# A change to a kernel

A Trainium2 kernel in raw Bass. Each change is traced through the code before it is run; then its result is given, and at the end why.

## The inputs

From the reference program:

~~~python
D_MODEL = 1024
BATCH = 1
SEQ = 256
DEPTH = 1
HEAD_DIM = 64
NSA_HEADS = 8
NSA_GROUPS = 2
NSA_REP = NSA_HEADS // NSA_GROUPS
CMP_BLOCK = 32
CMP_STRIDE = 16
CMP_HIDDEN = 256
SEL_BLOCK = 64
SEL_TOPK = 16
NSA_WINDOW = 512
NSA_QBLOCK = 128
SWA_HEADS = 8
SWA_KV_HEADS = 2
SWA_REP = SWA_HEADS // SWA_KV_HEADS
SWA_WINDOW = 128
SWA_QBLOCK = 128
D_FF = 4 * D_MODEL
NUM_BUCKETS = 32
MAX_DISTANCE = 1024
N_BIAS_HEADS = NSA_HEADS + SWA_HEADS
RMS_EPS = 1e-6
NSA_Q_DIM = NSA_HEADS * HEAD_DIM
NSA_KV_DIM = NSA_GROUPS * HEAD_DIM
SWA_Q_DIM = SWA_HEADS * HEAD_DIM
SWA_KV_DIM = SWA_KV_HEADS * HEAD_DIM
IN_SIZES = (NSA_Q_DIM,) + (NSA_KV_DIM,) * 6 + (3 * NSA_HEADS, SWA_Q_DIM, SWA_KV_DIM, SWA_KV_DIM, D_MODEL, D_MODEL)
IN_DIM = int(sum(IN_SIZES))
IN_OFFSETS = tuple(int(o) for o in np.cumsum(IN_SIZES)[:-1])
EPS = 1e-6
POOL_WINDOWS = (2, 4, 8, 16)
POOL_GROUPS = 4
POOL_WIDTH = D_MODEL // 2
POOL_GROUP_DIM = POOL_WIDTH // POOL_GROUPS
DN_HEADS = 8
CONV_WIDTH = 4
def setup_inputs(seed=0):
    out = dict(first_inputs(seed))
    for name, value in second_inputs(seed + 1).items():
        if name != "x":
            out[name + "_2"] = value
    return out
def setup_inputs(seed=0):
    import zlib
    import numpy as np
    out = dict(_drawn_inputs(seed))
    spreads = {}
    factors = {'attn_sinks': 6.288, 'dn_norm_w_2': 4.043, 'ffn_norm_w_2': 2.957}
    for name, (base, spread) in spreads.items():
        noise = np.random.default_rng([zlib.crc32(name.encode()), seed]).standard_normal(out[name].shape)
        drawn = base * np.exp(spread * noise) if base else spread * noise
        out[name] = jnp.asarray(drawn.astype(out[name].dtype))
    for name, factor in factors.items():
        out[name] = (out[name] * factor).astype(out[name].dtype)
    return out
~~~

## The kernel

This version passes the check below. Parts that the changes do not touch are left out, as marked.

~~~python
import math
import numpy as np
import concourse.bass as bass
from concourse import mybir
from concourse.alu_op_type import AluOpType as ALU
F32 = mybir.dt.float32
F32R = mybir.dt.float32r
U32 = mybir.dt.uint32
ACT = mybir.ActivationFunctionType
AX = mybir.AxisListType.X
P = 128
SEQ = 256
TT = SEQ // P
D = 1024
KC = D // P
HEADS = 8
HD = 64
CMP_BLOCK, CMP_STRIDE = 32, 16
N_CMP = (SEQ - CMP_BLOCK) // CMP_STRIDE + 1
D_FF = 4 * D
EPS = 1e-6
# ... lines 22 to 25 left out
CHUNK = 64
N_CHUNKS = SEQ // CHUNK
LEVELS = 6
UNITS = TT * HEADS
N_KEYS = 128
TOPK = 16
# ... lines 32 to 110 left out
def build(nc, x, consts, params, gains, weights, keys_in, expert_down, expert_up, out):
    offset = {}
    def sb(name, shape, dt=F32):
# ... lines 114 to 116 left out
        return nc.alloc_sbuf_tensor_at(name, shape, F32R, offset=offset[under] + 4 * lo)
# ... lines 118 to 120 left out
    h_tok = sb("residual", [P, TT, D])
    uT = sb("normed_T", [P, KC, SEQ])
    gain_bc = sb("gain_rows", [P, 2, D])
    stat = sb("norm_stats", [P, 3, 8, 16])
    WORK = 30240
    work = sb("work", [P, WORK])
    small = sb("small", [P, 384])
    psum = nc.alloc_psum_tensor("psum", [P, 8, 512], F32)
    bias_dram = nc.dram_tensor("bias_rows_dram", [2, HEADS, P, BIAS_ROW], F32)
    def C(name):
        lo, n = CONST[name]
        return cst[:, lo:lo + n]
# ... lines 133 to 135 left out
    def view(tensor, lo, *dims):
        n = int(np.prod(dims))
        names = [f"d{i}" for i in range(len(dims))]
        v = tensor[:, lo:lo + n]
        if len(dims) == 1:
            return v
        return v.rearrange(f"p ({' '.join(names)}) -> p {' '.join(names)}",
                           **{a: s for a, s in zip(names[1:], dims[1:])})
# ... lines 144 to 171 left out
    branch_out = view(work, 24576, TT, D)
    normed = view(work, 26624, TT, D)
# ... lines 174 to 181 left out
    sq_junk = work[:, 28672:28672 + 1024]
# ... lines 183 to 209 left out
    normed2 = view(work, 12384, TT, D)
    xn = view(work, 0, TT, D)
    q_peer = view(work, 2048, 16, SEQ)
    key_scores = view(work, 6144, UNITS, 2, N_KEYS)
# ... lines 214 to 220 stand in the diff
    cand = view(work, routing + 256, 16, 16)
    cand_left = view(work, routing + 512, 256)
# ... lines 223 to 264 left out
    def S(name):
        if name not in sems:
            sems[name] = nc.alloc_semaphore(name)
        return sems[name]
    bank_full = [nc.alloc_semaphore(f"bank{b}_full") for b in range(8)]
    bank_free = [nc.alloc_semaphore(f"bank{b}_free") for b in range(8)]
# ... lines 271 to 276 left out
    def full(eng, name, bank=0):
        b, n = filled[name, bank]
        eng.wait_ge(bank_full[b], n)
        return psum[:, b, :]
    def freeing(eng):
        def free(ins, name, bank=0):
            b, n = filled[name, bank]
            ins.then_inc(bank_free[b], 1)
            eng.wait_ge(bank_free[b], n)
        return free
    signalled = {}
    def landed(eng, name):
        signalled[name] = signalled.get(name, 0) + 1
        eng.wait_ge(S(name), signalled[name])
# ... lines 291 to 296 stand in the diff
    def half_views(h):
        n, name, cut = SPLIT_SLABS[h // 2]
        kcs = 4 if name == "mlp_out" else KC
        hi = w_hi[HI_PLACES[h]][:, :].rearrange("p (k n) -> p k n", k=KC if cut == "features" else kcs // 2)
        loaded, low = (t[:, n % RING, :].rearrange("p (k n) -> p k n", k=kcs) for t in (ring, w_lo))
        if cut == "features":
            part = slice((h % 2) * 256, (h % 2) * 256 + 256)
            return loaded[:, :, part], low[:, :, part], hi
        part = slice((h % 2) * kcs // 2, (h % 2 + 1) * kcs // 2)
        return loaded[:, part, :], low[:, part, :], hi
    def half_read(eng, h):
        n, name, cut = SPLIT_SLABS[h // 2]
        if name == "mlp_out":
            eng.wait_ge(S("mlp_out_half_read"), h - HIDDEN_HALF + 1)
# ... lines 311 to 315 left out
    with block as block:
        @block.tensor
        def _(pe):
            next_bank = [0]
            slab_n = [0]
            def open_bank(name, i=0):
                b = next_bank[0]
                next_bank[0] = (b + 1) % 8
                if fills[b]:
                    pe.wait_ge(bank_free[b], fills[b])
                fills[b] += 1
                filled[name, i] = (b, fills[b])
                return psum[:, b, :]
            def close_bank(ins, name, i=0):
                ins.then_inc(bank_full[filled[name, i][0]], 1)
# ... lines 331 to 335 left out
            def slab_read(name, i=0):
                slab_last.append(filled[name, i])
# ... lines 338 to 352 stand in the diff
                for i in range(n_banks):
                    ps = open_bank(name, i)
# ... lines 355 to 358 left out
                    close_bank(ins, name, i)
                slab_read(name, n_banks - 1)
# ... lines 361 to 374 left out
            def split_features(name, groups=4):
                for i in range(2):
# ... lines 377 to 383 left out
                    close_bank(ins, name, i)
                slab_read(name, 1)
            def split_rows(name, src_hi, src_lo, width, bank=0):
                banks = [open_bank(name, bank + t) for t in range(TT)]
                for part in range(2):
                    hi, lo = take_half()
                    for t in range(TT):
                        tok = slice(t * P, (t + 1) * P)
                        for k in range(KC // 2):
                            c = part * KC // 2 + k
                            ins = three(banks[t][:, 0:width], src_hi[:, c, tok], src_lo[:, c, tok], hi[:, k, 0:width], lo[:, k, 0:width],
                                        c == 0, c == KC - 1)
                        if part:
# ... lines 397 to 404 stand in the diff
            pe.wait_ge(S("more_constants_loaded"), 16)
            pe.wait_ge(S("parameters_loaded"), 16)
            buckets = C("buckets").rearrange("p (a m) -> p a m", a=2)
            for table in range(2):
                for h in range(HEADS):
                    ps = open_bank(f"bias{table}", h)
                    col = table * HEADS + h
                    close_bank(mm(ps[:, 0:BIAS_ROW], PR("rel_bias")[0:33, col:col + 1].to_broadcast([33, P]),
# ... lines 413 to 415 left out
            def att_scores(n):
                br, t = ATT[n]
                width = (t + 1) * P
# ... lines 419 to 539 left out
            def token_major_out(name, src, ready, count):
                pe.wait_ge(ready, count)
                for half in range(2):
                    w = take_slab().rearrange("p (k n) -> p k n", k=KC)
                    for t in range(TT):
                        ps = open_bank(name, half * TT + t)
                        for k in range(KC):
                            ins = mm(ps[:, :], src[:, k, t * P:(t + 1) * P], w[:, k, :], k == 0, k == KC - 1)
                        close_bank(ins, name, half * TT + t)
                    slab_read(name, half * TT + TT - 1)
# ... lines 550 to 557 stand in the diff
                split_features(f"mlp_in{s}")
            for t in range(TT):
                for half in range(2):
                    open_bank("mlp_out", 2 * t + half)
# ... lines 562 to 571 stand in the diff
                            ins = three(psum[:, b, :], hidden_hi[:, f, tok], hidden_lo[:, f, tok], hi[:, k, cols], lo[:, k, cols],
                                        f == 0, f == 31)
                            if f == 31:
                                close_bank(ins, "mlp_out", 2 * t + half)
                if j < 15:
                    ins.then_inc(S("mlp_out_half_read"), 1)
                    if j % 2:
# ... lines 579 to 586 stand in the diff
                pe.wait_ge(S("squares_ready"), s + 1)
                for i in range(2):
                    ps = open_bank(f"ssq{s}", i)
                    for a in range(2):
                        ins = mm(ps[:, a * SEQ:(a + 1) * SEQ], C("ones"), square_buf[:, s % 2, 2 * i + a, :])
                    close_bank(ins, f"ssq{s}", i)
            for s in range(6):
                feature_major(f"qkv{s}", uT, KC)
                if s == 0:
                    ps = open_bank("beta_a")
# ... lines 597 to 692 left out
            for c in range(N_CHUNKS):
                t, r = c // 2, (c % 2) * CHUNK
                rows = slice(r, r + CHUNK)
                cols = slice(t * P + r, t * P + r + CHUNK)
# ... lines 697 to 724 left out
            for i in range(4):
                ps = open_bank("dn_T", i)
# ... lines 727 to 730 left out
                close_bank(ins, "dn_T", i)
            for i in range(4):
                drained(pe, "dn_T", i)
# ... lines 734 to 741 stand in the diff
                feature_major(f"query{s}", uT, KC)
                if s == 0:
# ... lines 744 to 746 left out
                for t in range(TT):
                    ps = open_bank(f"key_scores{s}", t)
# ... lines 749 to 751 left out
                    close_bank(ins, f"key_scores{s}", t)
# ... lines 753 to 755 left out
            def up_step(n, t, first=False, last=False):
                for i in range(TOPK):
                    s = i % UP_ROWS
                    pe.wait_ge(S("diag_ready"), n * TOPK + i + 1)
                    pe.wait_ge(up_in[s], 16 * ((n * TOPK + i) // UP_ROWS + 1))
                    for half in range(2):
                        ins = mm(psum[:, filled["y", 2 * t + half][0], :], diags[:, i % DIAGS, :], up_rows[s][:, half * 512:(half + 1) * 512],
                                 first and i == 0, last and i == TOPK - 1)
                    ins.then_inc(S("up_used"), 1)
            for n in range(UNITS):
                up_step(n, n % 2, first=n < TT, last=n >= UNITS - TT)
        @block.vector
        def _(dve):
            free = freeing(dve)
            chained = [0]
            V = nc.vector
            def settle(ins):
# ... lines 773 to 796 stand in the diff
                    ps = full(dve, name, i)
                    free(V.tensor_tensor(uT[:, 2 * i:2 * i + 2, :], ps.rearrange("p (a n) -> p a n", a=2),
                                         bc(g[:, 2 * i:2 * i + 2], [P, 2, SEQ], 2), ALU.mult), name, i)
            def drain_T_low(name, gain):
                g = PR(gain)
# ... lines 802 to 807 left out
                                                      in1=u_hi[:, c, :].bitcast(F32), op0=ALU.mult, op1=ALU.subtract)
                    free(last, name, i)
# ... lines 810 to 817 stand in the diff
                ps = full(dve, "mix_T", i)
                for a in range(2):
                    c = 2 * i + a
                    last = V.tensor_scalar(u_hi[:, c, :], ps[:, a * SEQ:(a + 1) * SEQ], g_mix[:, c:c + 1], None, ALU.mult)
                settle(last)
# ... lines 823 to 826 left out
                free(last, "mix_T", i)
            def att_softmax(n):
                br, t = ATT[n]
                width = (t + 1) * P
# ... lines 831 to 846 left out
            def att_combine(n):
# ... lines 848 to 858 left out
                dst = o_swa[:, t, :] if br == 2 else (o_nsa[:, t, :] if br == 0 else o_tmp)
# ... lines 860 to 864 left out
            def drain_cmp_in():
                for kv in range(2):
                    ps = full(dve, "cmp_kv", kv).rearrange("p (g m c l) -> p g m c l", g=2, c=8, l=2)
                    for lp in range(2):
                        rows = slice(lp * HD, (lp + 1) * HD)
                        for a in range(2):
                            for g in range(2):
                                dst = cmp_in[rows, kv, a * 8:(a + 1) * 8, g * 16:g * 16 + N_CMP]
# ... lines 873 to 928 left out
            for t in range(TT):
# ... lines 930 to 933 left out
                V.tensor_tensor(o_nsa[:, t, :], o_nsa[:, t, :], o_tmp, ALU.add).then_inc(S("o_nsa_ready"), 1)
# ... lines 935 to 943 left out
            for i in range(4):
# ... lines 945 to 947 left out
                c = slice(2 * i, 2 * i + 2)
                settle(V.tensor_tensor(mixed_T[:, c, :], mixed_T[:, c, :], gate_a[:, c, :], ALU.add))
                settle(V.tensor_copy(mixed_hi[:, c, :], mixed_T[:, c, :]))
# ... lines 951 to 970 stand in the diff
                    f = 4 * s + 2 * i
                    drained(dve, f"mlp_in{s}", i)
                    hid = hidden[:, f:f + 2, :]
                    settle(V.tensor_tensor(hid, hid, hid, ALU.mult))
                    settle(V.tensor_copy(hidden_hi[:, f:f + 2, :], hid))
# ... lines 976 to 984 stand in the diff
            def conv(s):
                for i in range(2):
                    drained(dve, f"qkv{s}", i)
                for j in range(CONV_TAPS):
                    for a in range(4):
                        c = 4 * s + a
                        src = pre[:, c, j:j + SEQ]
                        if j == 0:
                            last = V.tensor_scalar(post[:, c, :], src, cw[:, c, 0:1], None, ALU.mult)
                        else:
                            last = V.scalar_tensor_tensor(out=post[:, c, :], in0=src, scalar=cw[:, c, j:j + 1], in1=post[:, c, :],
                                                          op0=ALU.mult, op1=ALU.add)
# ... lines 997 to 1129 left out
            for n in range(2):
                u = slice(8 * n, 8 * n + 8)
                sq = X[:, u, :]
                settle(V.tensor_tensor(sq, o_tok[:, u, :], o_tok[:, u, :], ALU.mult))
                settle(V.reduce_sum(stat[:, 0, 5, 8 * n:8 * n + 8], sq, AX))
            V.tensor_scalar(stat[:, 1, 5, :], stat[:, 0, 5, :], 1.0 / P, EPS, ALU.mult, ALU.add).then_inc(S("variance_ready"), 1)
            landed(dve, "variance_ready")
            for i in range(4):
                if i == 0:
                    drained(dve, "gate2_a0", 1)
# ... lines 1140 to 1146 stand in the diff
            drained(dve, "z0", 1)
            drained(dve, "z1", 1)
# ... lines 1149 to 1154 left out
            for i in range(4):
# ... lines 1156 to 1159 left out
                last = V.tensor_tensor(mixed2_T[:, 2 * i:2 * i + 2, :], mixed2_T[:, 2 * i:2 * i + 2, :], gate_b2[:, 2 * i:2 * i + 2, :], ALU.add)
            last.then_inc(S("mixed2_ready"), 1)
            landed(dve, "mixed2_ready")
            for half in range(2):
                for t in range(TT):
                    i = half * TT + t
                    ps = full(dve, "mix_out", i)
                    hcol = h_tok[:, t, half * 512:(half + 1) * 512]
# ... lines 1168 to 1175 stand in the diff
                    chain(V.max(top_v[:, half, 0:8], values))
                    chain(V.match_replace(left[:, half, :], top_v[:, half, 0:8], values, -3e38))
                    chain(V.max(top_v[:, half, 8:16], left[:, half, :]))
                    V.max_index(top_i[:, half, 0:8], top_v[:, half, 0:8], values)
                    chain(V.max_index(top_i[:, half, 8:16], top_v[:, half, 8:16], left[:, half, :]))
                V.tensor_copy(top_f, top_i)
                chain(V.tensor_tensor(cand, bc(top_v[:, 0, :], [P, 16, 16], 2), bc(top_v[:, 1, :], [P, 16, 16], 1), ALU.add))
# ... lines 1183 to 1201 left out
            class Chain:
                def __init__(self, sem, base):
                    self.sem, self.base, self.n = sem, base, 0
                def __call__(self, ins):
                    self.n += 1
                    ins.then_inc(self.sem, 1)
                    dve.wait_ge(self.sem, self.base + self.n)
# ... lines 1209 to 1215 left out
            def do_dots(n):
                t, par = n % TT, n % UNIT_BUFS
                for i in range(TOPK):
                    s = i % DOWN_ROWS
                    dve.wait_ge(down_in[s], 16 * ((n * TOPK + i) // DOWN_ROWS + 1))
                    if i >= 1:
                        dve.wait_ge(S("dots_done"), n * TOPK + i)
                    V.tensor_tensor_reduce(out=dot_junk, in0=xn[:, t, :], in1=down_rows[:, s, :], scale=1.0, scalar=0.0,
                                           op0=ALU.mult, op1=ALU.add, accum_out=dots[:, par, i:i + 1]).then_inc(S("dots_done"), 1)
                    landed(dve, "dots_done")
            def do_coefs(n):
# ... lines 1227 to 1232 left out
                if n >= UNIT_BUFS:
                    dve.wait_ge(S("diag_ready"), (n - UNIT_BUFS + 1) * TOPK)
# ... lines 1235 to 1237 left out
            for n in range(UNITS):
                if n + 1 < UNITS:
# ... lines 1240 to 1253 stand in the diff
            A = nc.scalar
            def copy(out_, in_, scale=1.0):
                return A.activation(out_, in_, ACT.Copy, scale=scale)
# ... lines 1257 to 1259 left out
            def weight_high(h):
# ... lines 1261 to 1266 left out
                copy(high, loaded).then_inc(S("weight_hi_ready"), 1)
            def drain_T_high(name, gain):
# ... lines 1269 to 1279 left out
            scale = float(HD) ** -0.5
# ... lines 1281 to 1300 left out
            for t in range(TT):
                ps = full(act, "v_att", t)
                A.activation(nsa_gate[:, t, :, :].rearrange("p h b -> p (h b)"), ps[:, 384:408], ACT.Sigmoid).then_inc(S("nsa_gate_ready"), 1)
# ... lines 1304 to 1307 left out
            def att_exp(n):
                br, t = ATT[n]
                width = (t + 1) * P
# ... lines 1311 to 1322 left out
            def drain_gate(name, dst, s, func=ACT.Sigmoid):
# ... lines 1324 to 1358 left out
            for kv in range(2):
                act.wait_ge(S("cmp_pre_ready"), kv + 1)
                a = cmp_act[:, kv, :, :].rearrange("p a b -> p (a b)")
                A.activation(a, a, ACT.Gelu_apprx_tanh).then_inc(S("cmp_act_ready"), 1)
# ... lines 1363 to 1368 left out
            A.activation(a, a, ACT.Exp).then_inc(S("cmp_exp_ready"), 1)
            landed(act, "cmp_exp_ready")
            for i in range(2):
                ps = full(act, "o_swa_T", i)
                free(copy(o_swa_T[:, 2 * i:2 * i + 2, :].rearrange("p a n -> p (a n)"), ps), "o_swa_T", i)
            ps = full(act, "cmp_pT")
            free(copy(cmp_pT.rearrange("p t n -> p (t n)"), ps[:, 0:256]), "cmp_pT")
            weight_high(18)
            weight_high(19)
            for i in range(2):
                ps = full(act, "o_nsa_T", i)
                free(copy(o_nsa_T[:, 2 * i:2 * i + 2, :].rearrange("p a n -> p (a n)"), ps), "o_nsa_T", i)
            weight_high(20)
            weight_high(21)
# ... lines 1383 to 1393 stand in the diff
                ps = full(act, f"mlp_in{j // 2}", j % 2)
                free(A.activation(hidden[:, 2 * j:2 * j + 2, :].rearrange("p a n -> p (a n)"), ps, ACT.Relu), f"mlp_in{j // 2}", j % 2)
                weight_high(MLP_HALF + 3 + j)
            for h in range(HIDDEN_HALF + 3, SPLIT_HALVES):
# ... lines 1398 to 1406 stand in the diff
                    c = 4 * s + 2 * i
                    free(copy(pre[:, c:c + 2, 3:3 + SEQ], ps.rearrange("p (a n) -> p a n", a=2)), f"qkv{s}", i)
            def silu(s):
                act.wait_ge(S("conv_ready"), s + 1)
                a = post[:, 4 * s:4 * s + 4, :].rearrange("p a n -> p (a n)")
                A.activation(a, a, ACT.Silu).then_inc(S("silu_ready"), 1)
# ... lines 1413 to 1428 left out
            A.activation(a_exp, a_abs, ACT.Exp).then_inc(S("a_exp_done"), 1)
# ... lines 1430 to 1432 left out
            A.activation(a_ln, a_exp, ACT.Ln, bias=1.0).then_inc(S("softplus_ready"), 1)
# ... lines 1434 to 1455 left out
            A.activation(k_dec, k_dec, ACT.Exp).then_inc(S("e_factors_ready"), 1)
            landed(act, "e_factors_ready")
            full(act, "pool", 1)
            for G in range(4):
                ps = full(act, "decay_rows", G)
                A.activation(eR[:, 4 * G:4 * G + 4, :].rearrange("p a n -> p (a n)"), ps, ACT.Exp).then_inc(S("decay_rows_copied"), 1)
# ... lines 1462 to 1466 left out
                A.activation(a, a, ACT.Exp).then_inc(S("decay_ready"), 1)
# ... lines 1468 to 1482 left out
            for G in range(4):
                u = slice(4 * G, 4 * G + 4)
                ps = full(act, "u", G)
                free(copy(v_tok[:, u, :].rearrange("p a n -> p (a n)"), ps), "u", G)
                ps = full(act, "wT", G)
                free(copy(XT[:, u, :].rearrange("p a n -> p (a n)"), ps), "wT", G)
            drain_gate("gate2_b1", gate_b2, 1)
            for c in range(N_CHUNKS):
                t, r = c // 2, (c % 2) * CHUNK
                rows = slice(r, r + CHUNK)
                for hg in range(2):
# ... lines 1494 to 1499 stand in the diff
            scores_by_head = key_scores.rearrange("p (h t) a n -> p h t (a n)", t=TT)
            def drain_query(s):
                for i in range(2):
                    ps = full(act, f"query{s}", i)
                    free(copy(q_peer[:, 4 * s + 2 * i:4 * s + 2 * i + 2, :].rearrange("p a n -> p (a n)"), ps), f"query{s}", i)
                for t in range(TT):
                    ps = full(act, f"key_scores{s}", t)
                    free(copy(scores_by_head[:, 2 * s:2 * s + 2, t, :], ps.rearrange("p (h n) -> p h n", h=2)), f"key_scores{s}", t)
            def gate_exp(n):
                par = n % UNIT_BUFS
                act.wait_ge(S("routed"), n + 1)
                A.activation(gate_e[:, par, :], gate_e[:, par, :], ACT.Exp, accum_out=gate_s[:, par, 0:1]).then_inc(S("gate_exp_ready"), 1)
                landed(act, "gate_exp_ready")
            def gelu(n):
                par = n % UNIT_BUFS
                act.wait_ge(S("dots_done"), (n + 1) * TOPK)
                A.activation(acts[:, par, :], dots[:, par, :], ACT.Gelu).then_inc(S("gelu_ready"), 1)
                landed(act, "gelu_ready")
            def diagonals(n):
                par = n % UNIT_BUFS
                act.wait_ge(S("coef_ready"), n + 1)
                for i in range(TOPK):
                    if n or i >= DIAGS:
                        act.wait_ge(S("up_used"), n * TOPK + i - DIAGS + 1)
                    A.activation(diags[:, i % DIAGS, :], C("ident"), ACT.Copy, scale=coef[:, par, i:i + 1]).then_inc(S("diag_ready"), 1)
# ... lines 1525 to 1532 left out
            for n in range(UNITS):
                if n + 2 < UNITS:
                    gate_exp(n + 2)
                if n + 1 < UNITS:
                    gelu(n + 1)
                diagonals(n)
        @block.gpsimd
# ... lines 1540 to 1550 stand in the diff
                loaded, low, high = half_views(h)
                G_.tensor_tensor(low, loaded, high.bitcast(F32), ALU.subtract).then_inc(S("weight_lo_ready"), 1)
                landed(pool, "weight_lo_ready")
# ... lines 1554 to 1565 stand in the diff
                    full(pool, f"ssq{s - 2}", 1)
                a = post[:, 4 * s:4 * s + 4, :]
                G_.tensor_tensor(square_buf[:, s % 2, :, :], a, a, ALU.mult).then_inc(S("squares_ready"), 1)
                landed(pool, "squares_ready")
            for G in range(4):
                t, h0 = G // 2, (G % 2) * 4
                u = slice(4 * G, 4 * G + 4)
                pool.wait_ge(S("decay_ready"), G + 1)
                G_.tensor_tensor(Dm[:, u, :], Dm[:, u, :], bc(C("strict_neg"), [P, 4, P], 1), ALU.mult).then_inc(S("strict_done"), 1)
                landed(pool, "strict_done")
                pool.wait_ge(S("strict_done"), G + 1)
                G_.tensor_tensor(Dm[:, u, :], Dm[:, u, :], bc(beta[:, t, h0:h0 + 4], [P, 4, P], 2), ALU.mult)
                G_.tensor_tensor(DTm[:, u, :], DTm[:, u, :], bc(C("tri"), [P, 4, P], 1), ALU.mult).then_inc(S("masked_decay_ready"), 1)
                landed(pool, "masked_decay_ready")
            levels = C("levels").rearrange("p (k n) -> p k n", k=LEVELS)
            for k in range(LEVELS):
                for G in range(4):
# ... lines 1583 to 1589 left out
                        else:
                            full(pool, f"P{k2}", G2)
# ... lines 1592 to 1599 stand in the diff
            def down(n, i):
                if i == 0:
                    pool.wait_ge(S("routed"), n + 1)
                if n or i >= DOWN_ROWS:
                    pool.wait_ge(S("dots_done"), n * TOPK + i - DOWN_ROWS + 1)
                gather(expert_down, down_rows[:, i % DOWN_ROWS, :], expert[:, n % UNIT_BUFS, i:i + 1], down_in[i % DOWN_ROWS])
            def up(n, i):
                if n or i >= UP_ROWS:
                    pool.wait_ge(S("up_used"), n * TOPK + i - UP_ROWS + 1)
                gather(expert_up, up_rows[i % UP_ROWS], expert[:, n % UNIT_BUFS, i:i + 1], up_in[i % UP_ROWS])
            for n in range(AHEAD):
                for i in range(TOPK):
                    down(n, i)
            for n in range(UNITS):
                for i in range(TOPK):
                    if (n, i) == (0, 4):
                        full(pool, "key_scores3", 1)
# ... lines 1617 to 1623 stand in the diff
            for n in range(N_SLABS):
                if n == N_SLABS - 2:
                    b, v = filled["mix_out", 3]
                    sp.wait_ge(bank_full[b], v)
                    sp.dma_start(keys, keys_in.rearrange("p (a n) -> p a n", n=N_KEYS)).then_inc(S("keys_loaded"), 16)
                if n >= RING:
                    b, v = slab_last[n - RING]
                    if b == "mlp":
                        sp.wait_ge(S("mlp_out_half_read"), v)
                    else:
                        sp.wait_ge(bank_full[b], v)
                sp.dma_start(ring[:, n % RING, :], weights[n]).then_inc(slab_in[n % RING], 16)
# ... lines 1636 to 1646 stand in the diff
    def slab(w, k=KC):
        w = np.pad(w, ((0, 0), (0, SLAB // k - w.shape[1])))
# ... lines 1649 to 1668 left out
    cols = [k0, k0 + 512, q0, q0 + 512, v0, v0 + 512, 0, z0, z0 + 512, ga0, ga0 + 512, gb0, gb0 + 512]
# ... lines 1670 to 1717 left out
~~~

## The check

Each version is built for the chip and then run in the instruction-level simulator with its race detector on. The run must end, and the outputs must be finite and agree with the reference within bounds. A version can fail by a data race, a semaphore race, a deadlock, NaN or inf, wrong values, a read of memory that it has not written, or a refusal by the build. The simulator fills memory that was never written with NaN and refuses most reads of bytes that still belong to an earlier tile.

## Change 1, to the kernel above

~~~diff
--- before.py
+++ after.py
@@ -214,7 +214,7 @@
     up_rows = [view(work, 10240 + s * D, D) for s in range(4)] + [view(work, 2048 + s * D, D) for s in range(4)]
     keys = view(work, 14336, 16, N_KEYS)
     dot_junk = view(work, 16384, D)
-    normed3 = view(work, 2048, TT, D)
+    result = view(work, 20480, TT, D)
     routing = 17408
     down_rows = view(work, 20480, DOWN_ROWS, D)
     left = view(work, routing, 2, N_KEYS)
@@ -291,6 +291,10 @@
     def drained(eng, name, bank=0):
         b, n = filled[name, bank]
         eng.wait_ge(bank_free[b], n)
+    RSTDS = [(0, None), (1, 0), (1, 1), (2, 0), (2, 1), (3, 0), (3, 1), (4, 0), (4, 1), (5, None), (6, 0), (6, 1), (7, 0), (7, 1)]
+    SQUARES = {(1, 0): 3, (1, 1): 4, (2, 0): 5, (2, 1): 6, (3, 0): 8, (3, 1): 10, (4, 0): 11, (4, 1): 12, (6, 0): 15, (6, 1): 16}
+    def rstd_done(eng, n, t=None):
+        eng.wait_ge(S("rstd_ready"), RSTDS.index((n, t)) + 1)
     ATT = ((0, 1), (1, 1), (2, 1), (0, 0), (1, 0), (2, 0))
     def att_banks(t):
         return 4 if t else 2
@@ -338,15 +342,18 @@
             def mm(o, l, r, start=True, stop=True):
                 return nc.tensor.matmul(o, l, r, start=start, stop=stop)
             ident = C("ident")
-            def transposes(name, src, n_banks=4):
-                for i in range(n_banks):
-                    ps = open_bank(name, i)
-                    for a in range(2):
-                        for t in range(TT):
+            def transposes(name, src, n_banks=4, norm=None):
+                banks = [open_bank(name, i) for i in range(n_banks)]
+                for t in range(TT):
+                    if norm is not None:
+                        pe.wait_ge(S("normed_ready"), TT * norm + t + 1)
+                    for i in range(n_banks):
+                        for a in range(2):
                             c = 2 * i + a
-                            ins = nc.tensor.transpose(ps[:, a * SEQ + t * P:a * SEQ + (t + 1) * P],
+                            ins = nc.tensor.transpose(banks[i][:, a * SEQ + t * P:a * SEQ + (t + 1) * P],
                                                       src[:, t, c * P:(c + 1) * P], ident)
-                    close_bank(ins, name, i)
+                        if t == TT - 1:
+                            close_bank(ins, name, i)
             def feature_major(name, moving, kcs, groups=4, last=True):
                 w = take_slab().rearrange("p (k n) -> p k n", k=kcs)
                 n_banks = (groups + 1) // 2
@@ -397,8 +404,7 @@
                             close_bank(ins, name, bank + t)
                 slab_read(name, bank + 1)
             pe.wait_ge(S("constants_loaded"), 16)
-            pe.wait_ge(S("normed_ready"), 1)
-            transposes("mix_T", normed)
+            transposes("mix_T", normed, norm=0)
             for i in range(4):
                 drained(pe, "mix_T", i)
             split_features("q_nsa")
@@ -550,8 +556,7 @@
             pe.wait_ge(S("mixed_ready"), 1)
             for half in range(2):
                 split_rows("w_out", mixed_hi, mixed_lo, 512, half * TT)
-            pe.wait_ge(S("normed_ready"), 2)
-            transposes("mlp_T", normed)
+            transposes("mlp_T", normed, norm=1)
             for i in range(4):
                 drained(pe, "mlp_T", i)
             for s in range(8):
@@ -562,10 +567,10 @@
             for j in range(16):
                 hi, lo = take_half()
                 pe.wait_ge(S("hidden_ready"), j + 1)
-                for k in range(2):
-                    f = 2 * j + k
-                    for t in range(TT):
-                        tok = slice(t * P, (t + 1) * P)
+                for t in range(TT):
+                    tok = slice(t * P, (t + 1) * P)
+                    for k in range(2):
+                        f = 2 * j + k
                         for half in range(2):
                             b = filled["mlp_out", 2 * t + half][0]
                             cols = slice(half * 512, (half + 1) * 512)
@@ -579,8 +584,7 @@
                         slab_last.append(("mlp", j + 1))
                 else:
                     slab_read("mlp_out", 3)
-            pe.wait_ge(S("normed_ready"), 3)
-            transposes("mix2_T", normed2)
+            transposes("mix2_T", normed2, norm=2)
             for i in range(4):
                 drained(pe, "mix2_T", i)
             def square_sums(s):
@@ -734,8 +738,7 @@
             feature_major("dn_up0", dn_T, KC)
             feature_major("dn_up1", dn_T, KC)
             token_major_out("mix_out", mixed2_T, S("mixed2_ready"), 1)
-            pe.wait_ge(S("normed_ready"), 4)
-            transposes("ffn_T", xn)
+            transposes("ffn_T", xn, norm=3)
             for i in range(4):
                 drained(pe, "ffn_T", i)
             for s in range(4):
@@ -773,24 +776,31 @@
                 chained[0] += 1
                 ins.then_inc(S("vector_chain"), 1)
                 dve.wait_ge(S("vector_chain"), chained[0])
-            def normalise(n, width, src, dst, gain=None):
-                for t in range(TT):
-                    last = V.tensor_tensor_reduce(out=sq_scratch(n), in0=src[:, t, :], in1=src[:, t, :], scale=1.0, scalar=0.0,
-                                                  op0=ALU.mult, op1=ALU.add, accum_out=stat[:, 0, n, t:t + 1])
-                    settle(last)
-                V.tensor_scalar(stat[:, 1, n, 0:TT], stat[:, 0, n, 0:TT], 1.0 / width, EPS, ALU.mult, ALU.add)\
-                    .then_inc(S("variance_ready"), 1)
+            def mean_squares(n, src, tiles, scratch):
+                for t in tiles:
+                    settle(V.tensor_tensor_reduce(out=scratch, in0=src[:, t, :], in1=src[:, t, :], scale=1.0, scalar=0.0,
+                                                  op0=ALU.mult, op1=ALU.add, accum_out=stat[:, 0, n, t:t + 1]))
+                cols = slice(tiles[0], tiles[-1] + 1)
+                V.tensor_scalar(stat[:, 1, n, cols], stat[:, 0, n, cols], 1.0 / D, EPS, ALU.mult, ALU.add).then_inc(S("variance_ready"), 1)
                 landed(dve, "variance_ready")
-                dve.wait_ge(S("rstd_ready"), n + 1)
-                for t in range(TT):
-                    r = stat[:, 2, n, t:t + 1]
-                    if gain is None:
-                        last = V.tensor_scalar(dst[:, t, :], src[:, t, :], r, None, ALU.mult)
-                    else:
-                        last = V.scalar_tensor_tensor(out=dst[:, t, :], in0=src[:, t, :], scalar=r, in1=gain, op0=ALU.mult, op1=ALU.mult)
-                return last
-            def sq_scratch(n):
-                return dot_junk if n >= 6 else (work[:, 28256:29280] if n == 4 else sq_junk)
+            def scaled(n, t, src, dst, gain=None, sem="normed_ready"):
+                r = stat[:, 2, n, t:t + 1]
+                if gain is None:
+                    ins = V.tensor_scalar(dst[:, t, :], src[:, t, :], r, None, ALU.mult)
+                else:
+                    ins = V.scalar_tensor_tensor(out=dst[:, t, :], in0=src[:, t, :], scalar=r, in1=gain, op0=ALU.mult, op1=ALU.mult)
+                ins.then_inc(S(sem), 1)
+                landed(dve, sem)
+            def branch_gain(name, bank, t, half, gain):
+                cols = slice(half * 512, (half + 1) * 512)
+                ps = full(dve, name, bank)
+                settle(V.tensor_tensor(branch_out[:, t, cols], ps, gain[:, cols], ALU.mult))
+            def add_branch(n, name, banks, t):
+                rstd_done(dve, n, t)
+                for half in range(2):
+                    cols = slice(half * 512, (half + 1) * 512)
+                    free(V.scalar_tensor_tensor(out=h_tok[:, t, cols], in0=branch_out[:, t, cols], scalar=stat[:, 2, n, t:t + 1],
+                                                in1=h_tok[:, t, cols], op0=ALU.mult, op1=ALU.add), name, banks[half])
             def drain_T(name, gain):
                 g = PR(gain)
                 for i in range(4):
@@ -810,8 +820,10 @@
             V.memset(cmp_act.rearrange("p a b c -> p (a b c)"), 0.0).then_inc(S("cmp_act_zero"), 1)
             landed(dve, "cmp_act_zero")
             dve.wait_ge(S("x_loaded"), 16)
-            normalise(0, D, h_tok, normed).then_inc(S("normed_ready"), 1)
-            landed(dve, "normed_ready")
+            mean_squares(0, h_tok, range(TT), sq_junk)
+            rstd_done(dve, 0)
+            for t in range(TT):
+                scaled(0, t, h_tok, normed)
             dve.wait_ge(S("parameters_loaded"), 16)
             g_mix = PR("g_mix")
             for i in range(4):
@@ -951,20 +963,15 @@
                 last = V.tensor_tensor(mixed_lo[:, c, :], mixed_T[:, c, :], mixed_hi[:, c, :].bitcast(F32), ALU.subtract)
             last.then_inc(S("mixed_ready"), 1)
             landed(dve, "mixed_ready")
-            def residual_norm(n, name, gain):
-                for i in range(4):
-                    drained(dve, name, i)
-                last = normalise(n, D, branch_out, branch_out, gain)
-                settle(last)
-                for t in range(TT):
-                    last = V.tensor_tensor(h_tok[:, t, :], h_tok[:, t, :], branch_out[:, t, :], ALU.add)
-                last.then_inc(S("residual_updated"), 1)
-                landed(dve, "residual_updated")
-                dve.wait_ge(S("residual_updated"), 1 if name == "w_out" else 2)
             dve.wait_ge(S("gains_loaded"), 16)
-            residual_norm(1, "w_out", gain_bc[:, 0, :])
-            normalise(2, D, h_tok, normed).then_inc(S("normed_ready"), 1)
-            landed(dve, "normed_ready")
+            branch_gain("w_out", 0, 0, 0, gain_bc[:, 0, :])
+            branch_gain("w_out", 1, 1, 0, gain_bc[:, 0, :])
+            for t in range(TT):
+                branch_gain("w_out", 2 + t, t, 1, gain_bc[:, 0, :])
+                add_branch(1, "w_out", (t, 2 + t), t)
+            for t in range(TT):
+                rstd_done(dve, 2, t)
+                scaled(2, t, h_tok, normed)
             drain_T_low("mlp_T", "g_mlp")
             for s in range(8):
                 for i in range(2):
@@ -976,9 +983,13 @@
                     V.tensor_tensor(hidden_lo[:, f:f + 2, :], hid, hidden_hi[:, f:f + 2, :].bitcast(F32), ALU.subtract)\
                         .then_inc(S("hidden_ready"), 1)
                     landed(dve, "hidden_ready")
-            residual_norm(3, "mlp_out", gain_bc[:, 1, :])
-            normalise(4, D, h_tok, normed2).then_inc(S("normed_ready"), 1)
-            landed(dve, "normed_ready")
+            for t in range(TT):
+                for half in range(2):
+                    branch_gain("mlp_out", 2 * t + half, t, half, gain_bc[:, 1, :])
+                add_branch(3, "mlp_out", (2 * t, 2 * t + 1), t)
+            for t in range(TT):
+                rstd_done(dve, 4, t)
+                scaled(4, t, h_tok, normed2)
             settle(V.memset(pre[:, :, 0:3], 0.0))
             drain_T("mix2_T", "g_mix2")
             cw = PR("conv_w").rearrange("p (c j) -> p c j", j=CONV_TAPS)
@@ -1140,7 +1151,7 @@
                     drained(dve, "gate2_a1", 1)
                 ps = full(dve, "pool_up", i).rearrange("p (a n) -> p a n", a=2)
                 free(V.tensor_tensor(mixed2_T[:, 2 * i:2 * i + 2, :], ps, gate_a2[:, 2 * i:2 * i + 2, :], ALU.mult), "pool_up", i)
-            dve.wait_ge(S("rstd_ready"), 6)
+            rstd_done(dve, 5)
             V.tensor_tensor(o_tok[:, :, :], o_tok[:, :, :], bc(stat[:, 2, 5, :], [P, UNITS, P], 2), ALU.mult)\
                 .then_inc(S("o_normed_ready"), 1)
             landed(dve, "o_normed_ready")
@@ -1168,8 +1179,9 @@
                     free(V.tensor_tensor(hcol, ps, hcol, ALU.add), "mix_out", i)
                     drained(dve, "mix_out", i)
             dve.wait_ge(S("gains_loaded"), 32)
-            normalise(6, D, h_tok, xn, gain_bc[:, 0, :]).then_inc(S("normed_ready"), 1)
-            landed(dve, "normed_ready")
+            for t in range(TT):
+                rstd_done(dve, 6, t)
+                scaled(6, t, h_tok, xn, gain_bc[:, 0, :])
             def route(n, par, chain):
                 for half in range(2):
                     values = key_scores[:, n, half, :]
@@ -1240,14 +1252,15 @@
                     do_route(n + 1)
                 do_dots(n)
                 do_coefs(n)
-            dve.wait_ge(S("up_used"), UNITS * TOPK)
-            for t in range(TT):
+            for t in range(TT):
+                dve.wait_ge(S("up_used"), (UNITS - TT + t + 1) * TOPK)
                 for half in range(2):
                     cols = slice(half * 512, (half + 1) * 512)
                     last = V.tensor_tensor(h_tok[:, t, cols], psum[:, filled["y", 2 * t + half][0], :], h_tok[:, t, cols], ALU.add)
-            settle(last)
-            normalise(7, D, h_tok, normed3, gain_bc[:, 1, :]).then_inc(S("result_ready"), 1)
-            landed(dve, "result_ready")
+                settle(last)
+                mean_squares(7, h_tok, (t,), dot_junk)
+                rstd_done(dve, 7, t)
+                scaled(7, t, h_tok, result, gain_bc[:, 1, :], "result_ready")
         @block.scalar
         def _(act):
             free = freeing(act)
@@ -1383,11 +1396,19 @@
             act.wait_ge(S("mixed_ready"), 1)
             weight_high(22)
             weight_high(23)
+            def squares(n, part, src):
+                A.activation(sq_junk[:, 0:src.shape[1]], src, ACT.Square, scale=D ** -0.5,
+                             accum_out=stat[:, 0, n, part:part + 1]).then_inc(S("norm_squares"), 1)
+                landed(act, "norm_squares")
+            def residual_squares(n, name, banks):
+                for t in range(TT):
+                    for b in banks[t]:
+                        drained(act, name, b)
+                    squares(n, t, h_tok[:, t, :])
             for half in range(2):
                 for t in range(TT):
-                    i = half * TT + t
-                    ps = full(act, "w_out", i)
-                    free(copy(branch_out[:, t, half * 512:(half + 1) * 512], ps), "w_out", i)
+                    squares(1, 2 * t + half, full(act, "w_out", half * TT + t))
+            residual_squares(2, "w_out", ((0, 2), (1, 3)))
             weight_high(24)
             drain_T_high("mlp_T", "g_mlp")
             for j in range(16):
@@ -1398,9 +1419,8 @@
                 weight_high(h)
             for t in range(TT):
                 for half in range(2):
-                    i = 2 * t + half
-                    ps = full(act, "mlp_out", i)
-                    free(copy(branch_out[:, t, half * 512:(half + 1) * 512], ps), "mlp_out", i)
+                    squares(3, 2 * t + half, full(act, "mlp_out", 2 * t + half))
+            residual_squares(4, "mlp_out", ((0, 1), (2, 3)))
             def drain_qkv(s):
                 for i in range(2):
                     ps = full(act, f"qkv{s}", i)
@@ -1494,6 +1514,12 @@
                     ps = full(act, f"o{c}", hg)
                     u = slice(t * HEADS + hg * 4, t * HEADS + hg * 4 + 4)
                     free(copy(o_tok[rows, u, :].rearrange("p a n -> p (a n)"), ps[rows, :]), f"o{c}", hg)
+            for half in range(2):
+                for t in range(TT):
+                    drained(act, "mix_out", half * TT + t)
+                    A.activation(dot_junk[:, 0:512], h_tok[:, t, half * 512:(half + 1) * 512], ACT.Square, scale=D ** -0.5,
+                                 accum_out=stat[:, 0, 6, 2 * t + half:2 * t + half + 1]).then_inc(S("norm_squares"), 1)
+                    landed(act, "norm_squares")
             for i in range(4):
                 ps = full(act, "ffn_T", i)
                 free(copy(uT[:, 2 * i:2 * i + 2, :].rearrange("p a n -> p (a n)"), ps), "ffn_T", i)
@@ -1540,11 +1566,25 @@
         def _(pool):
             free = freeing(pool)
             G_ = nc.gpsimd
-            def rstd(n, width=TT):
-                pool.wait_ge(S("variance_ready"), n + 1)
-                G_.tensor_tensor(stat[:, 2, n, 0:width], stat[:, 1, n, 0:width], C("neg_half")[:, 0:width], ALU.pow)\
+            def rstd(n, t=None, width=TT):
+                cols = slice(0, width) if t is None else slice(t, t + 1)
+                if (n, t) in SQUARES:
+                    pool.wait_ge(S("norm_squares"), SQUARES[n, t])
+                    sums = stat[:, 0, n, :]
+                    mean = sums[:, cols]
+                    if n in (1, 3, 6):
+                        mean = stat[:, 1, n, 2 + t:3 + t]
+                        G_.tensor_tensor(mean, sums[:, 2 * t:2 * t + 1], sums[:, 2 * t + 1:2 * t + 2], ALU.add).then_inc(S("mean_parts"), 1)
+                        landed(pool, "mean_parts")
+                    G_.tensor_tensor(stat[:, 1, n, cols], mean, C("eps"), ALU.add).then_inc(S("mean_parts"), 1)
+                    landed(pool, "mean_parts")
+                else:
+                    variances[0] += 1
+                    pool.wait_ge(S("variance_ready"), variances[0])
+                G_.tensor_tensor(stat[:, 2, n, cols], stat[:, 1, n, cols], C("neg_half")[:, 0:cols.stop - cols.start], ALU.pow)\
                     .then_inc(S("rstd_ready"), 1)
                 landed(pool, "rstd_ready")
+            variances = [0]
             pool.wait_ge(S("constants_loaded"), 16)
             def weight_low(h):
                 pool.wait_ge(S("weight_hi_ready"), h + 1)
@@ -1554,12 +1594,14 @@
             rstd(0)
             for h in range(MLP_HALF + 2):
                 weight_low(h)
-            rstd(1)
-            rstd(2)
+            for n in (1, 2):
+                for t in range(TT):
+                    rstd(n, t)
             for h in range(MLP_HALF + 2, SPLIT_HALVES):
                 weight_low(h)
-            rstd(3)
-            rstd(4)
+            for n in (3, 4):
+                for t in range(TT):
+                    rstd(n, t)
             for s in range(4):
                 pool.wait_ge(S("silu_ready"), s + 1)
                 if s >= 2:
@@ -1592,8 +1634,9 @@
                     G_.tensor_tensor(level_L[:, n % 2, :, :], Dm[:, 4 * G:4 * G + 4, :], bc(levels[:, k, :], [P, 4, P], 1), ALU.mult)\
                         .then_inc(S("level_L_ready"), 1)
                     landed(pool, "level_L_ready")
-            rstd(5, 16)
-            rstd(6)
+            rstd(5, width=16)
+            for t in range(TT):
+                rstd(6, t)
             def gather(table, dst, index, sem):
                 G_.indirect_dma_start(out=dst, out_offset=None, in_=table,
                                       in_offset=bass.IndirectOffsetOnAxis(ap=index, axis=0)).then_inc(sem, 16)
@@ -1617,7 +1660,8 @@
                     up(n, i)
                     if n + AHEAD < UNITS:
                         down(n + AHEAD, i)
-            rstd(7)
+            for t in range(TT):
+                rstd(7, t)
         @block.sync
         def _(sp):
             sp.dma_start(h_tok[:, :, :], x.rearrange("(t p) d -> p t d", p=P)).then_inc(S("x_loaded"), 16)
@@ -1636,11 +1680,12 @@
                 if n == 3:
                     sp.dma_start(gain_bc[:, :, :], gains[0:2].unsqueeze(0).to_broadcast([P, 2, D])).then_inc(S("gains_loaded"), 16)
                 if n == 40:
-                    sp.wait_ge(S("residual_updated"), 2)
+                    drained(sp, "mlp_out", 3)
                     sp.dma_start(gain_bc[:, :, :], gains[2:4].unsqueeze(0).to_broadcast([P, 2, D])).then_inc(S("gains_loaded"), 16)
-            sp.wait_ge(S("result_ready"), 1)
-            sp.dma_start(out.rearrange("(t p) d -> p t d", p=P), normed3).then_inc(S("result_stored"), 16)
-            sp.wait_ge(S("result_stored"), 16)
+            for t in range(TT):
+                sp.wait_ge(S("result_ready"), t + 1)
+                sp.dma_start(out[t * P:(t + 1) * P, :], result[:, t, :]).then_inc(S("result_stored"), 16)
+            sp.wait_ge(S("result_stored"), 16 * TT)
 def lay_out(a):
     w1 = a["w_in"][0]
     w2 = a["w_in_2"][0]
~~~

### Trace

1. The hunks in order:
- `result` (20480..22528) replaces `normed3` (2048..4096).
- `RSTDS`, `SQUARES` and `rstd_done` index `rstd_ready` and `norm_squares`.
- `transposes` opens all its banks first, runs t outermost, and waits on `normed_ready` per tile.
- The `mlp_out` matmuls run t outside k.
- DVE gains `mean_squares`, `scaled`, `branch_gain` and `add_branch`; `normalise` and `residual_norm` go, with `residual_updated`.
- The DVE tail works per t.
- ACT replaces its PSUM copies of `w_out` and `mlp_out` with `squares`, and adds squares for norms 2, 4 and 6.
- Pool `rstd` works per (n, t) and uses `C("eps")`.
- SP waits on `drained(sp, "mlp_out", 3)` and stores per tile.

2. Do the `norm_squares` constants match? ACT order for norm 1 is half then t: (h0,t0)=1, (h0,t1)=2, (h1,t0)=3, (h1,t1)=4. `SQUARES` has 3 and 4. Norm 2 gives 5 and 6. Norm 3 is t then half, so t0 ends at 8 and t1 at 10. Norm 4 gives 11 and 12. Norm 6 is half then t: 13, 14, 15, 16, and the table has 15 and 16. Part columns are `2 * t + half` in all three split cases, and Pool adds columns 2t and 2t+1. All agree.

3. Do `rstd_ready` and `variance_ready` agree? Pool calls 0, (1,0), (1,1), (2,0) ... (4,1), 5, (6,0), (6,1), (7,0), (7,1), which is exactly `RSTDS`. `rstd_done(dve, 5)` waits 10, and nine increments precede it. Pool's `variances` counts 1 for norm 0, 2 for norm 5, 3 and 4 for norm 7. DVE increments `variance_ready` once for norm 0, once for norm 5 and once per t for norm 7. `variances = [0]` is bound before the first call. Closed.

4. `normed_ready`: DVE increments twice each for norms 0, 2, 4 and 6. PE waits `TT * norm + t + 1`: 1,2; 3,4; 5,6; 7,8. These agree. Each bank closes only at t = 1 after its last transpose, and nothing accumulates there. Opening four banks first only moves the `bank_free` waits ahead of `normed_ready`; the four `w_out` banks are not among the next four in the ring, so `mlp_T` does not wait for them.

5. `mlp_out` order: at j = 15, t = 0 runs f = 30 and 31 and closes its two banks, then t = 1 does the same. Each of the four banks still sees f rising from 0 to 31, with start only at 0. The last `ins` is t = 1, k = 1, half = 1, so `mlp_out_half_read` still marks the end of the half. Closed.

6. Could the new ACT waits deadlock? ACT needs `bank_free` of `w_out` before norm 2. DVE frees it after `rstd_done(1, t)`, Pool produces that after `norm_squares` 3 or 4, and ACT has issued those four squares earlier. Delayed `weight_high(24)` is not in that cycle, provided Pool's `weight_low` calls before `rstd(1, t)` stay below half 24. The loop `weight_high(MLP_HALF + 3 + j)` following `weight_high(24)` gives MLP_HALF = 22, so Pool stops at 23. For norm 3 all halves are already converted. No cycle.

7. Who now reads the `w_out` banks? ACT runs `squares(1, 2 * t + half, full(act, "w_out", half * TT + t))`. `full` waits only `bank_full[b] >= n`, then the activation reads the 512 columns on 128 partitions. DVE runs `branch_gain("w_out", 0, 0, 0, ...)`, whose `ps = full(dve, name, bank)` waits for the same value, and then `V.tensor_tensor(branch_out[...], ps, ...)` reads the same bank and partitions. In the old code only ACT read these banks and DVE worked on the SBUF copy.

8. Is there any wait between the two readers? Bank 0 of `w_out`: ACT's increment is `norm_squares` 1, and its only waiters are ACT itself through `landed` and Pool at 3. DVE first hears of it in `rstd_done(dve, 1, 0)` inside `add_branch`, after banks 0, 1 and 2 have already been read by `branch_gain`. In the other direction, DVE's `settle` increments `vector_chain`, and no printed ACT line waits on it; ACT's first wait on DVE is `drained(act, ...)` in norm 2. `gains_loaded` comes from SP and orders neither. So both engines are released by one semaphore value onto one bank.

9. The same happens on `mlp_out`: ACT's `squares(3, 2 * t + half, ...)` and DVE's `branch_gain("mlp_out", 2 * t + half, ...)` walk banks 0, 1, 2, 3 in the same order, each starting on `bank_full`. Does read against read matter? The Trainium skill's PSUM page states that ScalarE and VectorE reading one bank and quadrant together raise `PSUM_COLLISION`, reads against reads included, with wrong data mostly returned, and that the hardware does not arbitrate. So this pair needs an order and has none.

10. Is the bank released too early? `free` in `add_branch` follows `rstd_done`, which follows all squares for that t, so PE cannot overwrite a bank ACT still reads. This closes the release but not the overlap of the reads.

11. Scratch: ACT writes `sq_junk` 28672..29696, beyond `normed`'s end at 28672. Norm 4 previously used 28256..29280; the owner of 29280..29696 there is in lines left out, though norm 3 used the full `sq_junk` just before. Norm 6 writes `dot_junk` 16384..16896 while `mix_out`'s later matmuls may still run; `mixed2_T`'s place is not printed. Neither is counted.

12. Tail: DVE waits `up_used` 240 for t = 0 and 256 for t = 1. Unit 14 ends t = 0's accumulation, unit 15 t = 1's, in different banks. `result` lies over `down_rows`, whose reads ended with the last dots on DVE; the remaining `up_rows` at 2048..6144 and 10240..14336 are clear of it. Two stores to distinct rows reach 32, as waited. SP's gain reload follows DVE's last `mlp_out` add, after both gain reads settled.

13. `C("eps")` is not defined in printed lines, so it decides nothing. Square scaled by 1024^-0.5 sums to the mean square, which is right.

14. Counts, order and values hold. The fault found is the unordered ACT and DVE reads of the `w_out` banks, met first at `w_out` 0 and repeated on `mlp_out`. The two engines are released together, so overlap is expected on ordinary schedules. The forecast is a PSUM bank conflict; the remaining doubt is whether the detector counts two reads.

Verdict before the run: it fails with a data race (chance of passing: 40 in 100).

### Result

The version failed with a data race.

~~~text
PsumBankConflict: PSUM bank conflict (core 0): Activation READ(psum) and the earlier DVE READ(psum) both use PSUM bank 7, partitions 0-31, and nothing orders them: the earlier instruction is DVE instruction #141 and engine Activation is only synchronized with DVE instructions through #140.
Prior Instruction I-5720 : DVE TensorTensor wait:S[bank7_full]>=13 out=[dt.float32@work_set+24576:[[30240, 128], [1, 512]]] in=[dt.float32@psum_set+3584:[[4096, 128], [1, 512]], dt.float32@gain_rows_set:[[2048, 128], [1, 512]]] op=AluOpType.mult  update:S[vector_chain]++1
Current Instruction I-8750 : ACT Activation wait:S[bank7_full]>=13 out=[dt.float32@work_set+28672:[[30240, 128], [1, 512]], dt.float32@norm_stats_set+16:[[384, 128], [1, 1]]] in=[dt.float32@psum_set+3584:[[4096, 128], [1, 512]], 0, 0.03125, 0] func=ActivationFunctionType.Square  update:S[norm_squares]++1
~~~

## Trying a fix

Steps 7 to 9 found it: I-5720 is DVE's `branch_gain` of `w_out` 0, I-8750 is ACT's first `squares(1, ...)`, both released by `bank7_full` 13. A repair must order every such pair; making `branch_gain` wait for that bank's `norm_squares` count covers `w_out` and `mlp_out`.

~~~diff
--- before.py
+++ after.py
@@ -795,4 +795,5 @@
                 cols = slice(half * 512, (half + 1) * 512)
                 ps = full(dve, name, bank)
+                dve.wait_ge(S("norm_squares"), bank + (1 if name == "w_out" else 7))
                 settle(V.tensor_tensor(branch_out[:, t, cols], ps, gain[:, cols], ALU.mult))
             def add_branch(n, name, banks, t):
~~~

ACT squares `w_out` banks 0 to 3 at counts 1 to 4 and `mlp_out` banks at 7 to 10, exactly `bank + 1` and `bank + 7`. Each ACT read then ends before DVE's. Those squares wait only on `bank_full`, so no cycle arises. The remaining doubt is scratch: `sq_junk` in norm 4 and `dot_junk` beside late `mix_out` matmuls rest on unprinted placements, and a second race may show there. Chance of passing: 66 in 100.

The patched version failed with a data race.

~~~text
RaceCondition: Single-core race (core 0)
WRITE(work) without proper synchronization with prior op READ(work) which is PE instruction #3477, but this WRITE is only synchronized with PE instructions through #3468.
Prior Instruction I-4127 :  PE Matmult wait:S[bank7_free]>=36 out=[dt.float32@psum_set+3584:[[4096, 128], [1, 512]]] in=[dt.float32@weight_ring_set:[[12288, 128], [1, 512]], dt.float32@work_set+16480:[[30240, 128], [1, 128]]] start_tensor_calc=True stop_tensor_calc=False tile_size=(128, 128) tile_position=(0, 0) 
Current Instruction I-9251 : ACT Activation wait:S[bank5_free]>=37 out=[dt.float32@work_set+16384:[[30240, 128], [1, 512]], dt.float32@norm_stats_set+96:[[384, 128], [1, 1]]] in=[dt.float32@residual_set:[[2048, 128], [1, 512]], 0, 0.03125, 0] func=ActivationFunctionType.Square  update:S[norm_squares]++1
~~~

### A second try, on top of the first

The first fault is gone; another one that it hid now shows. I-9251 is ACT's first norm 6 square (`norm_stats` 96 is column 0): it writes `dot_junk`, 16384 to 16896, after waiting only for `mix_out` 0 in bank 5. I-4127 is PE #3477, nine matmuls past #3468: eight for `mix_out` 1, then the first for `mix_out` 2, in bank 7, reading `mixed2_T` at 16480. All four `mix_out` groups read `mixed2_T`, so the scratch is still live. The old `normalise(6, ...)` reached `dot_junk` only after all four drains; the change's ACT loop set the race off. A repair can let the last `mix_out` matmul finish before the first square. Waiting for `full(act, "mix_out", 3)` does so for all four squares and needs no placement from a left-out line.

~~~diff
--- before.py
+++ after.py
@@ -1516,4 +1516,5 @@
                     u = slice(t * HEADS + hg * 4, t * HEADS + hg * 4 + 4)
                     free(copy(o_tok[rows, u, :].rearrange("p a n -> p (a n)"), ps[rows, :]), f"o{c}", hg)
+            full(act, "mix_out", 3)
             for half in range(2):
                 for t in range(TT):
~~~

The `bank_full` increment of `mix_out` 3 comes from PE's last reader of `mixed2_T`, so every `dot_junk` write follows those reads. No count changes: `norm_squares` still reaches 13 to 16. ACT's next PSUM work was `ffn_T`, which follows `mix_out` anyway, so no cycle appears. The run already got past norms 1 to 4; what remains untested is the rest of norm 6 and the per-tile tail, with `result` over `down_rows`, whose readers are DVE's finished dots. Chance of passing: 86 in 100.

The patched version passed the check.

The pass confirms both waits together, in the simulator; the patched version was not run on a chip. It cures the two faults: each shared bank gets an order, and `dot_junk` is written once no matmul reads `mixed2_T`. It gives up running the residual squares that follow `mix_out` 0 to 2 beside later `mix_out` matmuls, which a scratch clear of `mixed2_T` could keep.

## Why change 1 failed

The rule for the first fault is the Trainium skill's PSUM page: ScalarE and VectorE at one bank and quadrant at once raise `PSUM_COLLISION`, reads included. Before the change ACT alone read these banks; DVE waited on `drained` and used the SBUF copy. On hardware the collision would arise whenever the reads overlap; that was not run.

For the second, a wait on one bank orders only the matmuls up to that bank's last; scratch over a shared operand may be written only after the last read of the bytes it covers.

The trace in hindsight. Steps 7 and 8 decided the first fault, and step 9 supplied the rule about two reads and the same pair on `mlp_out`. The first run settles step 14's doubt: the detector does count two reads. Its printed scale 0.03125 confirms the 1024^-0.5 of step 13, and the patched version contains the same `C("eps")` use.

Step 11 named the second danger, `dot_junk` beside the later `mix_out` matmuls, but left it uncounted because the place of `mixed2_T` is not printed. The second run shows that it was a real fault, so step 14's "Counts, order and values hold" was false for order there. The pass reports no fault for step 11's other doubt, `sq_junk` in norm 4.

To carry over. When a change lets a second engine access a PSUM bank that another engine accesses, check that waits, direct or through a third engine, order the two wherever they share a quadrant; a shared `bank_full` wait alone does not, and two reads of one bank and quadrant conflict as well. When a change moves work earlier, check that its scratch is already dead at the new time.
